# A change to a kernel

A Trainium2 kernel in raw Bass. Each change is traced through the code before it is run; then its result is given, and at the end why.

## The inputs

From the reference program:

~~~python
D_MODEL = 1024
BATCH = 1
SEQ = 512
DEPTH = 1
N_HEADS_A = 8
HEAD_DIM_A = 64
N_IDX_HEADS = 16
IDX_DIM = 64
TOPK_MAX = 256
N_HEADS_B = 8
QK_NOPE_DIM = 64
QK_ROPE_DIM = 32
V_DIM_B = 64
Q_LORA = 384
KV_LORA = 256
D_MIX = N_HEADS_A * HEAD_DIM_A + N_HEADS_B * V_DIM_B
D_FF = 2816
ROPE_THETA = 10000.0
EPS = 1e-6
Q_BLOCK = 128
PROJ_SIZES = (
    N_HEADS_A * HEAD_DIM_A,
    HEAD_DIM_A,
    HEAD_DIM_A,
    N_IDX_HEADS * IDX_DIM,
    IDX_DIM,
    N_IDX_HEADS,
    Q_LORA,
    KV_LORA,
    QK_ROPE_DIM,
)
D_PROJ = sum(PROJ_SIZES)
CTX_LEN = 256
GRID_W = 64
D_CONV = 1024
CONV_W = 3
N_Q_HEADS = 8
N_KV_HEADS = 2
HEAD_DIM = 128
GROUP = N_Q_HEADS // N_KV_HEADS
N_MOD = 9
Q_W = N_Q_HEADS * HEAD_DIM
KV_W = N_KV_HEADS * HEAD_DIM
PIECE_WIDTHS = (D_CONV, D_CONV, D_CONV, Q_W, KV_W, KV_W, 2 * D_MODEL)
D_IN = int(sum(PIECE_WIDTHS))
SPLITS = tuple(int(s) for s in np.cumsum(PIECE_WIDTHS)[:-1])
_drawn_inputs = setup_inputs
def setup_inputs(seed=0):
    out = dict(first_inputs(seed))
    for name, value in second_inputs(seed + 1).items():
        if name != "x":
            out[name + "_2"] = value
    return out
def setup_inputs(seed=0):
    import zlib
    import numpy as np
    out = dict(_drawn_inputs(seed))
    spreads = {}
    factors = {'g_q_lat': 5.279,
     'g_kv_lat': 3.717,
     'ctx_2': 8.0,
     'c_ctx_2': 3.475,
     'b_mod_2': 2.702,
     'norm1_g_2': 3.57,
     'norm3_g_2': 3.589,
     'q_norm_g_2': 8.0,
     'k_norm_g_2': 8.0}
    for name, (base, spread) in spreads.items():
        noise = np.random.default_rng([zlib.crc32(name.encode()), seed]).standard_normal(out[name].shape)
        drawn = base * np.exp(spread * noise) if base else spread * noise
        out[name] = __import__('jax').numpy.asarray(drawn.astype(out[name].dtype))
    for name, factor in factors.items():
        out[name] = (out[name] * factor).astype(out[name].dtype)
    return out
~~~

## The kernel

This version passes the check below. Parts that the changes do not touch are left out, as marked.

~~~python
import concourse.bass as bass
from concourse import mybir
from contextlib import ExitStack
P = 128
F32 = mybir.dt.float32
F32R = mybir.dt.float32r
ACT = mybir.ActivationFunctionType
ALU = mybir.AluOpType
AX = mybir.AxisListType
ds = bass.ds
T, TC, D, DFF = 512, 256, 1024, 2816
KD = D // P
# ... lines 13 to 21 left out
IDX_HEADS, TOPK = 16, 128
# ... lines 23 to 25 left out
W_IN_TILES = ([("qi", j, 640 + j * P) for j in range(8)] + [("misc", 0, None), ("kv", 0, 512)]
# ... lines 27 to 37 left out
class Count:
    def __init__(self, sem):
        self.sem, self.n, self.turn = sem, 0, 0
    def inc(self, ins):
        self.n += 1
        return ins.then_inc(self.sem, 1)
    def settle(self, eng, ins):
        self.inc(ins)
        eng.wait_ge(self.sem, self.turn + self.n)
def build(nc, inp, out):
    ctx = ExitStack()
    with ctx:
        def sb(name, shape, dt=F32, st=ctx):
            return st.enter_context(nc.sbuf_tensor(name, shape, dt))
        def sem(name):
            return ctx.enter_context(nc.semaphore(name))
# ... lines 54 to 59 left out
        NLF = sb("NLF", [P, KD, T + TC], F32, nf)
        nf.close()
        NL = sb("NL", [P, KD, T + TC], F32R)
# ... lines 63 to 65 left out
        RAW = [sb(f"RAW{s}", [P, SLOT]) for s in range(2)]
# ... lines 67 to 69 left out
        WH = [sb(f"WH{s}", [P, SLOT], F32R) for s in range(2)]
        WL = [sb(f"WL{s}", [P, SLOT], F32R) for s in range(2)]
# ... lines 72 to 76 left out
        SAR, VAR = sb("SAR", [P, 2, T + TC], F32R, sr), sb("VAR", [P, 2, T + TC], F32R, sr)
        sr.close()
        SA = sb("SA", [P, 2, T + TC])
        VA = sb("VA", [P, 2, T + TC])
        RB = sb("RB", [P, T])
# ... lines 82 to 86 left out
        RT = sb("RT", [P, 3 * NT])
# ... lines 88 to 98 left out
        OUTB = sb("OUTB", [P, NT, D], F32, late)
        late.close()
        MW = [sb(f"MW{s}", [P, KD // 2, 2 * P], F32, ff) for s in range(2)]
# ... lines 102 to 115 left out
        VAP = sb("VAP", [P, NT, 2, P], F32, a1)
# ... lines 117 to 119 left out
        PERM = NLF[:, 0:2, T:T + TC].rearrange("p a (b c) -> p a b c", b=2)
        M8 = sb("M8", [P, 8], F32, a1)
        WI = sb("WI", [P, NT, IDX_HEADS], F32, a1)
# ... lines 123 to 149 left out
        B = [PS[:, i * 512:(i + 1) * 512] for i in range(8)]
        G, U, CG, CU = (B[0], B[2]), (B[1], B[3]), (B[4], B[6]), (B[5], B[7])
# ... lines 152 to 166 left out
        x_sq, x_rms = sem("x_sq"), sem("x_rms")
        first_loaded, first_hi, first_lo = sem("first_loaded"), sem("first_hi"), sem("first_lo")
        norm_lo2 = sem("norm_lo2")
# ... lines 170 to 176 stand in the diff
        ix_hi, ix_split = sem("ix_hi"), sem("ix_split")
        v_zero, v_mm, v_out = sem("v_zero"), sem("v_mm"), sem("v_out")
        pj_rope, pj_y, pj_cos, pj_sw, pj_rot = (sem(f"pj_{c}") for c in ("rope", "y", "cos", "sw", "rot"))
# ... lines 180 to 213 left out
        def loaded(b0, u, i=0):
            return i * 32 + 16 * sum(dmas[(b0 + u) % 2:b0 + u + 1:2])
# ... lines 216 to 232 left out
        MACC = RB[:, :].rearrange("p (v c) -> p v c", v=2)
        PAIR0 = {0: 0, 8: 4, 12: 6, 20: 10, 24: 12, 30: 15, 38: 19, 42: BOTH, 50: BOTH + 4, 54: BOTH + 6, 62: BOTH + 10,
                 66: BOTH + 12}
        assert M0["ffn3"] + NF + 8 == 2 * MOD_PAIRS
        def vectors(m0):
            return 2 if PAIR0[m0] < BOTH else 1
        def flipped(m0):
            return CXIN[:, 1:2, :] if m0 >= M0["ffn3"] else VA[:, :, T:T + TC]
# ... lines 241 to 264 left out
        def wait(eng, s, value):
            if value is not None:
                eng.wait_ge(s, value)
        VF, SF = VA[:, :, :].rearrange("p a t -> p (a t)"), SA[:, :, :].rearrange("p a t -> p (a t)")
        norms = []
        class Norm:
            def __init__(self, src, n, tok, gain, dst=None, shift=None, ready=None, early=False, rows=False):
                self.src, self.n, self.tok, self.gain, self.dst, self.shift = src, n, tok, gain, dst, shift
                self.ready = ready
                self.base, self.no = sum(m.n for m in norms if m.applied), sum(not m.rows for m in norms)
                self.rows, self.sq = rows, sum(m.n for m in norms if not m.rows)
# ... lines 276 to 278 left out
                self.lo, self.lo2 = sum(m.n - len(m.pooled) for m in norms if m.dst), sum(len(m.pooled) for m in norms)
                self.mm, self.acc = sum(m.sums for m in norms), sum(m.n - 2 for m in norms if m.early)
                self.low = sum(m.n for m in norms if m.dst)
                self.cols = tok // P
                self.dg = sum(m.cols for m in norms)
# ... lines 284 to 289 left out
        def scaled(m, k):
            return VF[:, (k % 3) * T:(k % 3 + 1) * T] if m.tok == T else VA[:, k % 2, T:T + TC]
# ... lines 292 to 297 left out
        def squares(m, k):
# ... lines 299 to 302 left out
            if m.tok < T:
                return SA[:, k % 2, T:T + TC]
            return VA[:, 0, 0:m.tok] if m.early and k == 0 else SA[:, k % 2, 0:m.tok]
        def x_src(k):
            return X[:, k, :]
        def n_dst(k):
            return NH[:, k, 0:T], NL[:, k, 0:T]
        def items_of(n):
            found = []
            for half, t in enumerate(W_IN_TILES[2 * n:2 * n + 2]):
                name, j = t[0], t[1]
                found += {"qi": [("rope", half, VA[:, half, 0:T])] if name == "qi" else None,
                          "qa": [("rope", half, QA[:, j, :])] if name == "qa" else None,
                          "misc": [("twice", half, VA[:, half, 0:T]), ("kr", half, None), ("wi", half, None)],
                          "kv": [("twice", half, KA[:, :]), ("va", half, None)], "lat": []}[name]
            return found
        ITEMS = [items_of(n) for n in range(10)]
        ITEM0 = [sum(len(x) for x in ITEMS[:n]) for n in range(11)]
# ... lines 321 to 329 stand in the diff
        NG = len(UNITS) // PER_GROUP
        def q_scores(u):
            kind, h, q = UNITS[u]
            keys = (q + 1) * P
            if kind == "b":
# ... lines 335 to 341 left out
        def qa_spare(j):
            return NL[64:128, 2 + 2 * (j % 2):4 + 2 * (j % 2), T:T + TC]
# ... lines 344 to 347 left out
        def pt_of(u):
            kind, h, q = UNITS[u]
            i = q if kind == "b" else h // 2
# ... lines 351 to 363 left out
        IX0 = {n: sum(2 * len(IN_W[m]) for m in IN_W if m < n) for n in range(6, 11)}
# ... lines 365 to 381 left out
        def low_of(j, q0, q1):
            if q0 == 1:
                return NL[:, 2 + j // 2, T + (j % 2) * P:T + (j % 2 + 1) * P]
# ... lines 385 to 396 left out
        def scaled_by(kind, u):
            return len([x for x in range(u + 1) if by_dve(x) == kind])
# ... lines 399 to 450 left out
        def modulated(which, src, tok, dst, ready, early=False, rows=False):
# ... lines 452 to 474 left out
        def q_bank(i):
            return (G, U)[i % 2][(q_b + i // 2) % 2]
# ... lines 477 to 495 left out
        def _(sp):
# ... lines 497 to 517 left out
            def gate_up(b0, n, wg, cg, wu, cu, m0=None):
                for b, j, s, _ in stage(sp, b0, n):
                    wait(sp, w_lo, after(b, -1))
# ... lines 521 to 525 left out
            def pairs(b0, n, w, k0, kn, c0, straight=False, m0=None):
                for b, j, s, _ in stage(sp, b0, n, straight):
                    if b0 == ba_b and j < 2:
                        sp.wait_ge(at2_s, 16 * (j + 1))
                    wait(sp, w_lo, after(b, -1))
# ... lines 531 to 536 left out
            def ffn(stages, wg, cg, wu, cu, wd, last=False, name=None):
                k0, m0 = 0, M0.get(name)
                for c, (kn, (bg, bd)) in enumerate(zip(CHUNKS, stages)):
                    gate_up(bg, kn, wg, cg + k0 * P, wu, cu + k0 * P, m0)
                    m1 = None if m0 is None else m0 + kn
                    m1 = None if last_mods(name, c) == 1 else m1
                    pairs(bd, KD // 2, wd, k0, kn, 0, last and c == 2, m1)
                    m0 = None if m1 is None or last_mods(name, c) == 2 else m1 + KD // 2
# ... lines 545 to 553 stand in the diff
                    for c0, width, at in (MISC if name == "misc" else ((c, P, 0),)):
                        sp.dma_start(raw[:, half, :, at:at + width],
                                     w_in[:, c0:c0 + width].rearrange("(k p) n -> p k n", p=P)).then_inc(w_loaded[s], 16)
                if n == 1:
                    sp.wait_ge(pe_done, w_in_b)
                    sp.wait_ge(mod_s, 8 * M0["ffn2"])
                    sp.dma_start(TA[:, :, :], inp["rope64"]).then_inc(a_loaded, 16)
                    for j in range(4):
                        sp.dma_start(TB[32 * j:32 * j + 32, :, :], inp["rope96"][64:96]).then_inc(a_loaded, 16)
# ... lines 563 to 568 stand in the diff
                             w_ukv[k * P:(k + 1) * P].rearrange("p (h c) -> p h c", h=HB)[:, :, 64:128])\
                    .then_inc(w_loaded[s], 16)
# ... lines 571 to 576 stand in the diff
                    for c0, c1, at in ((64, 96, 256), (0, 64, 0)):
                        sp.dma_start(RAW[s][:, k * 384 + at:k * 384 + at + 4 * (c1 - c0)]
                                     .rearrange("p (h c) -> p h c", h=4), rows[:, :, c0:c1]).then_inc(w_loaded[s], 16)
                for k in range(2):
# ... lines 581 to 622 left out
            def exchanged(done):
                for r in range(0, P, 32):
                    sp.dma_start(MX[r:r + 32, :, :], VA[r ^ 32:(r ^ 32) + 32, :, 0:T]).then_inc(done, 16)
# ... lines 626 to 645 left out
        def _(pe):
# ... lines 647 to 684 left out
            def norm_spread(m, banks_free):
                wait(pe, psum_free, banks_free)
# ... lines 687 to 698 left out
            def begin(b):
# ... lines 700 to 703 left out
                wait(pe, psum_free, after(b, -1))
            def tile(outs, wt, xs, kn, ready=None, m=None, between=None):
                for k in range(kn):
# ... lines 707 to 709 left out
                    if m is not None:
                        (o,), ((xh, xl),) = outs, xs
                        pe.wait_ge(norm_hi, m.low + k + 1)
# ... lines 713 to 725 left out
            def tiles(outs, wt, xs, kn, ready=None, m=None, within=None, halves=None, between=None):
# ... lines 727 to 729 left out
                for i, k in enumerate(ks):
# ... lines 731 to 736 left out
                    if m is not None:
                        pe.wait_ge(norm_hi, m.low + k + 1)
# ... lines 739 to 823 left out
            xb = [[[G[s][:, :]] for s in range(2)], [[U[s][:, :]] for s in range(2)]]
            xcb = [[[G[s][:, :], CG[s][:, 0:TC]] for s in range(2)], [[U[s][:, :], CU[s][:, 0:TC]] for s in range(2)]]
            XS = [part(NH, NL, 0, T)]
            XCS = XS + [part(NH, NL, T, T + TC)]
            HS = [part(HH, HL, 0, T)]
            HCS = HS + [part(HH, HL, T, T + TC)]
            def ffn(stages, m, h0, xs, hs, banks, last=False):
                for c, (kn, (bg, bd)) in enumerate(zip(CHUNKS, stages)):
# ... lines 832 to 841 left out
            x_spread(NT - 1)
            busy(8)
            ffn(ffn1, norm1, H0["ffn1"], XS, HS, xb)
            norm(norm_mix, w_in_b)
# ... lines 846 to 851 stand in the diff
                        pe.wait_ge(rope_out, i - 1)
                    o = B[4 + i % 2]
# ... lines 854 to 866 stand in the diff
                        p = {"twice": 2, "kr": 3}[kind]
                        last = pe.matmul(o[:, :], PERM[:, p // 2, p % 2, :], src, start=True, stop=True)
                    last.then_inc(rope_mm, 1)
            def values(t):
# ... lines 871 to 876 left out
                for k in range(2):
                    xh, xl = (z[:, (3, 7)[k], t * P:(t + 1) * P] for z in (NH, NL))
# ... lines 879 to 883 left out
            def index_pair(n):
                if n == 0:
                    pe.wait_ge(ix_split, 17)
                    pe.wait_ge(rope_out, ITEM0[5])
                if n == IX0[8] + 2:
                    pe.wait_ge(rope_out, ITEM0[10])
                if n == N1:
                    pe.wait_ge(psum_free, v_b)
                for i in (n, n + 1):
                    wait(pe, ix_relu, ix_bank_free(i))
# ... lines 894 to 902 left out
            for n in range(10):
# ... lines 904 to 920 left out
                if n == 0:
                    last = tiles(((G[s][:, :],), (U[s][:, :],)), wt, XS, KD, m=norm_mix)
                for half in range(len(W_IN_TILES[2 * n:2 * n + 2])) if n else ():
                    last = tile(((G, U)[half][s][:, :],), lambda k: wt(half, k), XS, KD, between=index_between(half))
# ... lines 925 to 931 stand in the diff
            def three(o, wh, wl, xh, xl, first, final):
                pe.matmul(o, wh, xh, start=first, stop=False)
                pe.matmul(o, wh, xl, start=False, stop=False)
                return pe.matmul(o, wl, xh, start=False, stop=final)
            def rope_product(n):
# ... lines 937 to 940 left out
                for k in range(3):
                    c = k * 384 + 256
                    wh, wl = (z[s][:, c:c + P] for z in (WH, WL))
                    last = three(B[6][:, :], wh, wl, NH[:, k, 0:T], NL[:, k, 0:T], k == 0, k == 2)
                last.then_inc(pj_rope, 1)
            def key_product(n, p):
# ... lines 947 to 949 left out
                elif n:
                    pe.wait_ge(pj_key_out, 2)
                elif p:
                    pe.wait_ge(ix_relu, len(INDEX))
                o = key_bank(n, p)
                for k in range(2):
                    c = 1152 + k * 256 + p * P
                    last = three(o[:, :], WH[s][:, c:c + P], WL[s][:, c:c + P],
                                 NH[:, (3, 7)[k], 0:T], NL[:, (3, 7)[k], 0:T], k == 0, k == 1)
                last.then_inc(pj_key, 1)
            def query_product(n, p):
# ... lines 961 to 963 left out
                elif n:
                    pe.wait_ge(pj_query_out, 4 * n - 2)
                for k in range(3):
                    c = k * 384 + p * P
                    wh, wl = (z[s][:, c:c + P] for z in (WH, WL))
                    last = three(B[5 + p][:, :], wh, wl, NH[:, k, 0:T], NL[:, k, 0:T], k == 0, k == 2)
# ... lines 970 to 1028 left out
            def values_step(j, t):
# ... lines 1030 to 1043 left out
                ins = pe.matmul(value_bank(g)[:, c0:T], v, pt_half(x)[:, t, c0:T], start=x == 0 and t == 0, stop=x == 1 and last)
                if last:
                    ins.then_inc(at_p, 1)
# ... lines 1047 to 1134 left out
            def key_sums():
                for i in range(2 * KVC):
# ... lines 1137 to 1142 left out
                    pe.matmul(o, ones[:, :], SA[:, h, at], start=True, stop=True).then_inc(hk_mm, 1)
# ... lines 1144 to 1246 left out
        def _(act):
            def split(s, at, b, cols=SLOT):
                act.wait_ge(w_loaded[1 - s], at)
                wait(act, pe_done, after(b, 0))
                act.activation(WH[1 - s][:, 0:cols], RAW[1 - s][:, 0:cols], ACT.Copy).then_inc(w_hi, 1)
# ... lines 1252 to 1274 left out
            def norm_high(m, k0=0, k1=None):
                if m.dst:
                    for k in range(k0, k1 or m.n):
# ... lines 1278 to 1281 left out
                        if m.shift:
                            ins = act.activation(m.dst(k)[0], scaled(m, k), ACT.Identity, bias=m.shift(k))
                        else:
                            ins = act.activation(m.dst(k)[0], scaled(m, k), ACT.Copy)
                        ins.then_inc(norm_hi, 1)
# ... lines 1287 to 1291 left out
            def ctx_work(j):
# ... lines 1293 to 1301 left out
                if 0 < j < 3:
                    for n in (2 * j - 2, 2 * j - 1):
                        act.wait_ge(ctx_tp, n + 1)
                        act.activation(CX[:, (n % 2) * 4:(n % 2) * 4 + 4, (n // 2) * P:(n // 2 + 1) * P],
                                       B[6 + n % 2][:, :].rearrange("p (f c) -> p f c", f=4), ACT.Copy).then_inc(ctx_out, 1)
            def gate_up(b0, n, tok, func=ACT.Silu, ahead=False, high=None):
                for b, j, s, at in stage(act, b0, n, high is not None, lead=2 if ahead else 0):
# ... lines 1309 to 1313 left out
                    wait(act, psum_free, after(b, -1))
                    if tok > T:
                        act.activation(SA[:, s, T:tok], CG[s][:, 0:tok - T], func)
                    act.activation(SA[:, s, 0:T], G[s][:, :], func).then_inc(gate_done, 1)
# ... lines 1318 to 1341 left out
            def out_copied(k):
                act.wait_ge(ot_done, k + 1)
                act.activation(OUTB[:, :, k * P:(k + 1) * P], B[4 + k % 3][:, :].rearrange("p (t c) -> p t c", t=NT),
                               ACT.Copy).then_inc(ot_out, 1)
            def ffn(stages, tok, m, ahead=True):
                for c, (kn, (bg, bd)) in enumerate(zip(CHUNKS, stages)):
                    ctx = m is norm_x1
                    gate_up(bg, kn, tok, ahead=ahead and c == 0, high=norm_c1 if ctx and c == 1 else None)
# ... lines 1350 to 1360 left out
            for h in range(2):
                act.wait_ge((first_loaded, w_loaded[0])[h], 16)
                ins = act.activation(WH[0][:, h * D:(h + 1) * D], RAW[0][:, h * D:(h + 1) * D], ACT.Copy)
                ins.then_inc((first_hi, w_hi)[h], 1)
            norm_high(norm1)
            act.wait_ge(v_loaded, 16)
            for v, name in enumerate(("c", "c_ctx")):
# ... lines 1368 to 1371 left out
            def index_relu(n):
                act.wait_ge(ix_mm, n + 1)
                wait(act, ix_acc, ix_slot_free(n))
                keys = (INDEX[n][0] + 1) * P
                act.activation(ix_relu_slot(n)[:, 0:keys], B[IX_BANK[n]][:, 0:keys], ACT.Relu).then_inc(ix_relu, 1)
            for n in range(10):
# ... lines 1378 to 1380 left out
                if n == 8:
                    act.activation(warm[:, :], eps[:, :], ACT.Sqrt)
                    act.wait_ge(rope_out, ITEM0[10])
                    norm_squares(norm_q, 0, 2)
                elif n == 9:
                    norm_squares(norm_q, 2, 3)
                for i in range(IX0.get(n, 0), IX0.get(n + 1, 0) if n in IN_W else 0):
                    index_relu(i)
                for i, half in enumerate(COPIED[n], COPY0[n]):
# ... lines 1390 to 1399 stand in the diff
            norm_squares(norm_kv, 1, 2)
            norm_high(norm_q, 0, 2)
            norm_root(norm_kv)
            norm_high(norm_q, 2, 3)
            def rope_copied(n):
# ... lines 1405 to 1407 left out
                act.activation(rope_y_of(n), B[6][:, :], ACT.Copy).then_inc(pj_y, 1)
            for n in range(N1, len(INDEX)):
# ... lines 1410 to 1413 left out
                for t in range(NT):
                    if n == VALUES_AT[t]:
# ... lines 1416 to 1420 left out
                        act.activation(o[:, :, 0, 0:64], v[:, :, 0, :], ACT.Copy)
                        act.activation(o[:, :, 1, 64:128], v[:, :, 1, :], ACT.Copy).then_inc(v_out, 1)
# ... lines 1423 to 1425 left out
            def queries_copied(n, p):
                act.wait_ge(pj_query, 2 * n + p + 1)
                for i in (2 * p, 2 * p + 1):
                    if n:
                        act.wait_ge(at_s, 4 * i + 4)
                    act.activation(QB[half_rows(i), i, :], B[5 + p][half_rows(i), :], ACT.Copy).then_inc(pj_query_out, 1)
# ... lines 1432 to 1439 left out
            def normalised(u):
# ... lines 1441 to 1443 left out
                act.activation(p, p, ACT.Copy, scale=stat(DEN, u)).then_inc(at_r, 1)
            def turned(u):
# ... lines 1446 to 1450 left out
                act.activation(pt_of(u), B[2 + u % 2][:, 0:keys].rearrange("p (s q) -> p s q", q=P), ACT.Copy)\
                    .then_inc(at_c, 1)
            def heads(g):
# ... lines 1454 to 1456 left out
                act.activation(o, i, ACT.Copy).then_inc(at_h, 1)
# ... lines 1458 to 1489 left out
            act.activation(RB[:, :], B[4][:, :], ACT.Copy).then_inc(f_rb, 1)
# ... lines 1491 to 1513 left out
            for h in range(KVC):
                act.activation(SA[:, h, 0:T], KXB[h], ACT.Square).then_inc(hk_sq, 1)
            for h in range(KVC):
                act.activation(SA[:, h, T:T + TC], KCB[h], ACT.Square).then_inc(hk_sq, 1)
            def q_high(i):
                act.wait_ge(hn_out, i + 1)
                act.activation(two(QT[:, i, :]), q_full(i), ACT.Copy).then_inc(hn_hi, 1)
            for b in range(q_b, v2_b):
# ... lines 1522 to 1531 left out
                for i in (2 * (b - q_b), 2 * (b - q_b) + 1):
                    if i >= 2:
                        act.wait_ge(hn_mm, i - 1)
                    act.activation(SA[:, i % 2, 0:T], q_bank(i), ACT.Square).then_inc(hn_sq, 1)
            def k_high(h):
                act.wait_ge(hk_out, h + 1)
                act.activation(KT[:, h, :], KTF[:, h, :], ACT.Copy).then_inc(hk_hi, 1)
# ... lines 1539 to 1553 left out
            def turned2(u):
                n = u // 4
                for x in range(2):
# ... lines 1557 to 1559 left out
                    act.activation(pt2_of(n, x, u % 4),
                                   B[4 + x][:, 0:3 * P].rearrange("p (t q) -> p t q", q=P),
                                   ACT.Copy).then_inc(at2_c, 1)
            def heads2(n):
                act.wait_ge(at2_v, n + 1)
                g, q = n // NT, n % NT
                act.activation(NH[:, g * 4:g * 4 + 4, q * P:(q + 1) * P],
                               o_bank(n)[:, :].rearrange("p (h q) -> p h q", h=4), ACT.Copy).then_inc(at2_h, 1)
            for u in range(1 - AHEAD, len(UNITS2)):
# ... lines 1569 to 1572 left out
                if SPLIT_AT <= u < SPLIT_AT + 8 and (u - SPLIT_AT) % 2 == 0:
# ... lines 1574 to 1576 left out
                    act.activation(WH[s][:, at], RAW[s][:, at], ACT.Copy).then_inc(w_hi if i == 3 else w_part, 1)
# ... lines 1578 to 1593 left out
            act.activation(OUTB[:, 1, :], OUTB[:, 1, :], ACT.Copy, scale=RT[:, 1:2]).then_inc(out_ready[1], 1)
        @block.vector
        def _(dve):
            own = Count(dve_s)
            def split(s, b, cols=SLOT):
                dve.wait_ge(w_hi, b + 2)
                dve.tensor_tensor(WL[1 - s][:, 0:cols], RAW[1 - s][:, 0:cols], WH[1 - s][:, 0:cols].bitcast(F32),
                                  ALU.subtract).then_inc(w_lo, 1)
# ... lines 1602 to 1609 left out
            def norm_scaled(m, k):
# ... lines 1611 to 1616 left out
                dve.scalar_tensor_tensor(out=o, in0=m.src(k), scalar=m.gain(k), in1=norm_bank(m)[:, 0:m.tok],
                                         op0=ALU.mult, op1=ALU.mult).then_inc(norm_x, 1)
            def norm_low(m, k):
                if k in m.pooled:
                    return
                dve.wait_ge(norm_hi, m.low + k + 1)
                h, l = m.dst(k)
                if m.shift:
                    ins = dve.scalar_tensor_tensor(out=l, in0=scaled(m, k), scalar=m.shift(k),
                                                   in1=h.bitcast(F32), op0=ALU.add, op1=ALU.subtract)
                else:
                    ins = dve.tensor_tensor(l, scaled(m, k), h.bitcast(F32), ALU.subtract)
                ins.then_inc(norm_lo, 1)
# ... lines 1630 to 1639 left out
            def mods(b0, j, s, m0):
# ... lines 1641 to 1644 left out
                if t == 0:
                    wait(dve, mod_z, None if isinstance(j, int) and j + m0 == 0 else j + m0)
                for k in range(KD // 2):
                    for v in range(nv):
                        n = nv * k + v
                        c = CV2[:, t * (KD // 2) + k, v:v + 1]
                        if n < nv and t == 0:
                            ins = dve.tensor_scalar(summed(m0)[:, v, :], MW[t][:, k, :], c, None, ALU.mult)
                        else:
                            dve.wait_ge(mod_s, j * 8 + (8 * m0 + (n - 1 if nv == 2 else 2 * n)))
                            ins = dve.scalar_tensor_tensor(out=summed(m0)[:, v, :], in0=MW[t][:, k, :], scalar=c,
                                                           in1=summed(m0)[:, v, :], op0=ALU.mult, op1=ALU.add)
                        ins.then_inc(mod_s, 2 // nv)
# ... lines 1658 to 1718 left out
            def gate_up(b0, n, tok, g0, h0, m0=None, low=None):
                for b, j, s, at in stage(dve, b0, n, low is not None, lead=2 if b0 in (ffn3[0][0], ffn2[0][0]) else 0):
# ... lines 1721 to 1736 left out
                    wait(dve, h_split, after(j + h0, -1))
                    if tok > T:
                        dve.tensor_tensor(VA[:, s, T:tok], SA[:, s, T:tok], CU[s][:, 0:tok - T], ALU.mult)
                    dve.tensor_tensor(VA[:, s, 0:T], SA[:, s, 0:T], U[s][:, :], ALU.mult).then_inc(psum_free, 1)
# ... lines 1741 to 1779 left out
            def out_scaled(k):
                dve.tensor_scalar(XG[:, k, :], X[:, k, :], vec("final", k), None, ALU.mult).then_inc(xg_done, 1)
            def ffn(stages, tok, name, by, by_ctx=None, last=False):
                g0, h0, m0 = G0[name], H0[name], M0.get(name)
                for c, (kn, (bg, bd)) in enumerate(zip(CHUNKS, stages)):
# ... lines 1785 to 1804 left out
            dve.tensor_tensor(WL[0][:, 0:D], RAW[0][:, 0:D], WH[0][:, 0:D].bitcast(F32), ALU.subtract).then_inc(first_lo, 1)
# ... lines 1806 to 1810 left out
            for q in range(4):
                fold = FOLD[:, 0:32]
                if q:
                    own.settle(dve, dve.tensor_tensor(fold, fold, ident[:, q * 32:q * 32 + 32], ALU.add))
                else:
                    own.settle(dve, dve.tensor_copy(fold, ident[:, 0:32]))
# ... lines 1817 to 1820 left out
            def index_sum(n):
# ... lines 1822 to 1825 left out
                wait(dve, ix_acc, ix_before(n))
                dve.scalar_tensor_tensor(out=acc, in0=ix_relu_slot(n)[:, 0:keys], scalar=WI[:, q, h:h + 1],
                                         in1=acc if ix_before(n) else CM[:, (NT - 1 - q) * P:T],
                                         op0=ALU.mult, op1=ALU.add).then_inc(ix_acc, 1)
            def select():
                for q in range(1, NT):
                    dve.wait_ge(ix_acc, IDX_HEADS if q == 1 else len(INDEX))
                    acc = BIAS[:, q - 1, 0:(q + 1) * P]
                    for r in range(TOPK // 8):
                        own.inc(dve.max(M8[:, :], acc))
                        n = own.n
                        yield
                        dve.wait_ge(dve_s, n)
                        own.inc(dve.match_replace(acc, M8[:, :], acc, 3 * NEG * 1e7))
                        n = own.n
                        yield
                        dve.wait_ge(dve_s, n)
                    own.settle(dve, dve.tensor_scalar(acc, acc, 2 * NEG * 1e7, NEG, ALU.is_gt, ALU.mult))
# ... lines 1844 to 1846 left out
                    next(selection, None)
            for n in range(10):
                b = w_in_b + n
                s = b % 2
# ... lines 1851 to 1857 stand in the diff
                    if n >= 8:
                        selected(1)
                if n == 9:
                    norm_inverse(norm_q)
                    selected(4)
                dve.wait_ge(pe_done, b + 1)
                for i, half in enumerate(COPIED[n], COPY0[n]):
# ... lines 1865 to 1875 stand in the diff
                        own.settle(dve, dve.tensor_tensor(VA[:, half, 0:T], y[:, :], TA[:, 0, :], ALU.mult))
                    if kind == "kr":
                        own.settle(dve, dve.tensor_tensor(KPE[64:96, :], y[64:96, :], TB[64:96, 0, :], ALU.mult))
                for half, t in enumerate(W_IN_TILES[2 * n:2 * n + 2]):
# ... lines 1880 to 1893 stand in the diff
                    if kind == "wi":
                        ins = dve.tensor_scalar(WI[:, :, :], turned[:, :, 96:96 + IDX_HEADS],
                                                float(IDX_HEADS * 64) ** -0.5, None, ALU.mult)
                    elif kind == "va":
                        dve.tensor_copy(VAP[:, :, 0, 0:64], turned[:, :, 64:128])
                        ins = dve.tensor_copy(VAP[:, :, 1, 64:128], turned[:, :, 64:128])
                    else:
# ... lines 1901 to 1907 stand in the diff
                    dve.wait_ge(rope_out, i + 1)
            norm_scaled(norm_q, 0)
            norm_scaled(norm_q, 1)
# ... lines 1911 to 1919 left out
            def rope_cos(n):
                dve.wait_ge(pj_y, n + 1)
                own.settle(dve, dve.tensor_tensor(RB[:, :], B[6][:, :], TB[:, 0, :], ALU.mult))
                dve.sem_inc(pj_cos, 1)
            def rope_sum(n):
# ... lines 1925 to 1928 left out
                own.settle(dve, dve.tensor_tensor(rotated_of(n), swap_bank(n)[:, :], TB[:, 1, :], ALU.mult))
                dve.tensor_tensor(rotated_of(n), rotated_of(n), RB[:, :], ALU.add).then_inc(pj_rot, 1)
            for n in range(N1 + 2, len(INDEX)):
                if n == SPLIT_PJ:
                    split(v_b % 2, v_b, PJ_COLS)
                elif n == ROPE_AT + 2:
                    rope_cos(0)
                elif n == SWAP_AT + 2:
# ... lines 1937 to 1951 left out
            def split_part(b, i):
                s, at = b % 2, slice(i * T, min((i + 1) * T, PJ_COLS if b == pj_b + 1 else SLOT))
                last = dve.tensor_tensor(WL[s][:, at], RAW[s][:, at], WH[s][:, at].bitcast(F32), ALU.subtract)
                if i == 3:
                    last.then_inc(w_lo, 1)
            def masked(u):
                kind, h, q = UNITS[u]
# ... lines 1959 to 1962 left out
                elif u == 1:
                    for i in range(4):
                        dve.wait_ge(pe_query[i], 16)
                bias = CM[:, (NT - 1 - q) * P:T] if kind == "b" or q == 0 else BIAS[:, q - 1, 0:keys]
                scale = float(96 if kind == "b" else 64) ** -0.5
# ... lines 1968 to 1970 left out
            def inverse(u):
# ... lines 1972 to 1974 left out
                else:
                    p = p_slot(u)[:, 0:(UNITS[u][2] + 1) * P]
                    own.settle(dve, dve.reciprocal(stat(DEN, u), stat(DEN, u)))
                    dve.tensor_scalar(p, p, stat(DEN, u), None, ALU.mult).then_inc(at_q, 1)
            def heads(g):
                dve.wait_ge(at_h, g + 1)
                i = value_bank(g)[:, :] if g < 4 else value_bank(g)[:, :].rearrange("p (h q) -> p h q", h=4)
                dve.tensor_tensor(heads_out(g, NL), i, heads_out(g, NH).bitcast(F32), ALU.subtract).then_inc(at_o, 1)
# ... lines 1983 to 2026 left out
            dve.memset(VA[:, :, 0:T + 2:T + 1], 0.0).then_inc(conv_s, 1)
            for b, j, s, at in stage(dve, conv_b, KD):
# ... lines 2029 to 2031 left out
                dve.tensor_tensor(VA[:, s, 1:T + 1], SA[:, s, 0:T], U[s][:, :], ALU.mult).then_inc(psum_free, 1)
                dve.wait_ge(psum_free, b + 1)
                o = M[:, ds(j, 1), :].rearrange("p a t -> p (a t)")
                for tap in range(3):
                    w = vecs[:, ds(j + (VEC["conv"][0] + tap * KD), 1)]
                    src = VA[:, s, tap:tap + T]
                    if tap == 0:
                        dve.tensor_scalar(o, src, w, None, ALU.mult).then_inc(conv_s, 1)
# ... lines 2040 to 2060 left out
            for b, j, s, at in stage(dve, gc_b, KD):
# ... lines 2062 to 2064 left out
                dve.tensor_tensor(M[:, ds(j, 1), :].rearrange("p a t -> p (a t)"), SA[:, s, 0:T], U[s][:, :],
                                  ALU.mult).then_inc(psum_free, 1)
# ... lines 2067 to 2085 left out
            for h in range(KVC):
                dve.wait_ge(hk_sq, h + 1)
                dve.tensor_scalar(VA[:, h, 0:T], KXB[h], vec("k_norm"), None, ALU.mult).then_inc(hk_z, 1)
            dve.wait_ge(hk_sq, 2 * KVC)
            for h in range(KVC):
                dve.tensor_scalar(KTF[:, h, 0:TC], KCB[h], vec("k_norm"), None, ALU.mult).then_inc(hk_z, 1)
            dve.wait_ge(hk_z, 2 * KVC)
            for b in range(q_b, v2_b):
# ... lines 2094 to 2103 left out
                for i in (2 * n, 2 * n + 1):
                    dve.wait_ge(hn_sq, i + 1)
                    dve.tensor_scalar(VA[:, i % 2, 0:T], q_bank(i), vec("q_norm"), None, ALU.mult).then_inc(hn_z, 1)
                dve.wait_ge(hn_z, 2 * n + 2)
                dve.sem_inc(psum_free, 1)
            def maximum2(u):
# ... lines 2110 to 2116 left out
                dve.tensor_scalar(nm, nm, q_root(g, e, q), None, ALU.mult).then_inc(at2_m, 1)
# ... lines 2118 to 2138 left out
            def normalised2(u):
# ... lines 2140 to 2143 left out
                dve.tensor_scalar(p, p, d, None, ALU.mult).then_inc(at2_r, 1)
# ... lines 2145 to 2150 left out
            for u in range(len(UNITS2)):
                normalised2(u)
                if SPLIT_AT < u <= SPLIT_AT + 8 and (u - SPLIT_AT) % 2 == 1:
# ... lines 2154 to 2156 left out
                    ins = dve.tensor_tensor(WL[s][:, at], RAW[s][:, at], WH[s][:, at].bitcast(F32), ALU.subtract)
                    if i == 3:
                        ins.then_inc(w_lo, 1)
# ... lines 2160 to 2165 left out
            for b, j, s, at in stage(dve, ba_b, KD // 2, True):
# ... lines 2167 to 2172 left out
                for half in range(2):
                    dve.wait_ge(dve_s, own.n)
# ... lines 2175 to 2183 left out
            for t in (0, 2, 3):
                ins = dve.tensor_scalar(OUTB[:, t, :], OUTB[:, t, :], RT[:, t:t + 1], None, ALU.mult)
                ins.then_inc(out_ready[t], 1)
        @block.gpsimd
        def _(pool):
            def hidden(b0, n, tok, g0):
                for b, j, s, _ in stage(pool, b0, n):
# ... lines 2191 to 2193 left out
                    pool.tensor_copy(h, VA[:, s, 0:tok]).then_inc(pool_s, 1)
                    pool.wait_ge(pool_s, j + (g0 + 1))
                    pool.tensor_tensor(l, VA[:, s, 0:tok], h.bitcast(F32), ALU.subtract).then_inc(h_split, 1)
# ... lines 2197 to 2200 left out
            def branch(b0, h_to, l_to, y0):
                for b, j, s, _ in stage(pool, b0, KD // 2, True):
                    pool.wait_ge(psum_free, b + 1)
                    for half in range(2):
                        t = 2 * j + half
                        pool.tensor_copy(h_to[:, t, :], VA[:, half, 0:T]).then_inc(y_part, 1)
# ... lines 2207 to 2222 left out
            def lows(m):
                for k in m.pooled:
                    pool.wait_ge(norm_hi, m.low + k + 1)
                    h, l = m.dst(k)
                    pool.tensor_tensor(l, scaled(m, k), h.bitcast(F32), ALU.subtract).then_inc(norm_lo2, 1)
# ... lines 2228 to 2235 left out
            for i in range(9):
                n, half = divmod(i, 2)
                pool.wait_ge(rope_out, ITEM0[n] + half + 1)
# ... lines 2239 to 2247 left out
                else:
                    pool.tensor_tensor(KIL[:, :], y, hi.bitcast(F32), ALU.subtract).then_inc(ix_split, 1)
# ... lines 2250 to 2252 left out
            pool.wait_ge(rope_out, ITEM0[10])
# ... lines 2254 to 2259 left out
            for j in range(4):
                pool.tensor_copy(qa_high(j), two_halves(QA[:, j, :])).then_inc(qa_hi, 1)
                pool.wait_ge(qa_hi, j + 1)
                pool.tensor_tensor(two_halves(QAR[:, j, :]), two_halves(QA[:, j, :]), qa_high(j).bitcast(F32),
                                   ALU.subtract).then_inc(qa_lo, 1)
            high = NL[:, 6:8, T:T + TC]
            pool.tensor_copy(high[0:64], two_halves(KA[0:64, :])).then_inc(ka_hi, 1)
# ... lines 2267 to 2307 left out
def _constants():
    import numpy as np
    f32 = np.float32
    def rope(dim):
# ... lines 2312 to 2358 left out
~~~

## The check

Each version is built for the chip and then run in the instruction-level simulator with its race detector on. The run must end, and the outputs must be finite and agree with the reference within bounds. A version can fail by a data race, a semaphore race, a deadlock, NaN or inf, wrong values, a read of memory that it has not written, or a refusal by the build. The simulator fills memory that was never written with NaN and refuses most reads of bytes that still belong to an earlier tile.

## Change 1, to the kernel above

~~~diff
--- before.py
+++ after.py
@@ -170,7 +170,7 @@
         out_r = sem("out_r")
         xg_done, ot_done, ot_out, out_ready = sem("xg_done"), sem("ot_done"), sem("ot_out"), [sem(f"out_ready{t}") for t in range(NT)]
         rope_y, rope_mm, rope_out = sem("rope_y"), sem("rope_mm"), sem("rope_out")
-        rope_low, perm_r = sem("rope_low"), sem("perm_r")
+        rope_x = [sem(f"rope_x{half}") for half in range(2)]
         lat_out = sem("lat_out")
         a_loaded = sem("a_loaded")
         ix_mm, ix_relu, ix_acc = sem("ix_mm"), sem("ix_relu"), sem("ix_acc")
@@ -321,9 +321,15 @@
         COPIED = [[h for h, t in enumerate(W_IN_TILES[2 * n:2 * n + 2]) if t[0] != "lat"] for n in range(10)]
         COPY0 = [sum(len(x) for x in COPIED[:n]) for n in range(11)]
         ROPES = [x[0] == "rope" for found in ITEMS for x in found]
-        PERMR = NL[:, 6, T:T + P]
-        def rope_parts(i, half):
-            return SAR[:, half, 0:T], (SAR, VAR)[half][:, :, T:T + TC]
+        TURNS = [not x for x in ROPES]
+        def exchanged_of(half):
+            return (SA, VA)[half][:, :, T:T + TC]
+        def done_items(n, half):
+            return ITEM0[n] + len([x for x in ITEMS[n] if x[1] <= half])
+        def rope_turn(i, half):
+            return len([x for x in sum(ITEMS, [])[:i + 1] if x[0] == "rope" and x[1] == half])
+        def by_two(x):
+            return x.rearrange("p (a t) -> p a t", a=2)
         UNITS = [("b", h, q) for h in range(HB) for q in range(NT)] + \
             [("a", h, q) for q in range(NT) for h in (*range(0, HA, 2), *range(1, HA, 2))]
         PER_GROUP = 8
@@ -545,9 +551,18 @@
                     k0 += kn
             ffn(ffn1, inp["w1_gate"][0], 0, inp["w1_up"][0], 0, inp["w1_down"][0], name="ffn1")
             w_in, w_uq, w_ukv = inp["w_in"][0], inp["w_uq"][0], inp["w_ukv"][0]
+            def rope_exchanged(n):
+                for half, y in enumerate(COPIED[n]):
+                    if W_IN_TILES[2 * n + y][0] in ("qi", "qa"):
+                        sp.wait_ge(rope_y, COPY0[n] + half + 1)
+                        for r in range(0, P, 32):
+                            sp.dma_start(exchanged_of(y)[r:r + 32],
+                                         by_two(SA[r ^ 32:(r ^ 32) + 32, y, 0:T])).then_inc(rope_x[y], 16)
             for n in range(10):
                 b = w_in_b + n
                 s = b % 2
+                if n >= 3:
+                    rope_exchanged(n - 3)
                 sp.wait_ge(w_lo, b - 1)
                 raw = RAW[s][:, :].rearrange("p (h k c) -> p h k c", h=2, k=KD)
                 for half, (name, j, c) in enumerate(W_IN_TILES[2 * n:2 * n + 2]):
@@ -563,6 +578,7 @@
                     sp.dma_start(PERM, inp["perms"].rearrange("p (a b) c -> p a b c", a=2)).then_inc(a_loaded, 16)
                     sp.dma_start(CM[:, :], inp["causal"]).then_inc(a_loaded, 16)
             s = v_b % 2
+            rope_exchanged(7)
             sp.wait_ge(w_lo, v_b - 1)
             for k in range(2):
                 sp.dma_start(RAW[s][:, k * 512:(k + 1) * 512].rearrange("p (h c) -> p h c", h=HB),
@@ -571,6 +587,7 @@
             for n in range(2):
                 b = pj_b + n
                 s = b % 2
+                rope_exchanged(8 + n)
                 sp.wait_ge(w_lo, b - 1)
                 for k in range(3):
                     rows = w_uq[k * P:(k + 1) * P, n * 384:(n + 1) * 384].rearrange("p (h c) -> p h c", h=4)
@@ -846,6 +863,9 @@
             def items(n, i0=0, i1=None):
                 for i, (kind, half, _) in list(enumerate(ITEMS[n], ITEM0[n]))[i0:i1]:
                     y = COPY0[n] + COPIED[n].index(half)
+                    if kind == "rope":
+                        assert y % 2 == half
+                        continue
                     src = SA[:, y % 2, 0:T]
                     pe.wait_ge(rope_y, y + 1)
                     if i >= 2:
@@ -854,13 +874,6 @@
                     if kind in ("wi", "va"):
                         for t in range(NT):
                             last = pe.transpose(o[:, t * P:(t + 1) * P], src[:, t * P:(t + 1) * P], ident[:, :])
-                    elif kind == "rope":
-                        assert y % 2 == half
-                        pe.wait_ge(rope_low, sum(ROPES[:i + 1]))
-                        high, low = rope_parts(i, half)
-                        pe.matmul(o[:, :], PERMR, high, start=True, stop=False)
-                        last = pe.matmul(o[:, :].rearrange("p (a t) -> p a t", a=2), PERMR, low,
-                                         start=False, stop=True)
                     else:
                         if kind == "twice":
                             pe.matmul(B[6 + i % 2][:, :], PERM[:, 0, 1, :], src, start=True, stop=True)
@@ -925,7 +938,6 @@
                     if half == 0:
                         if n == 1:
                             pe.wait_ge(a_loaded, 16 * A_LOADS)
-                            pe.wait_ge(perm_r, 1)
                         if len(W_IN_TILES[2 * n:2 * n + 2]) == 2:
                             items(n - 1, 0, 2)
                 last.then_inc(pe_done, 1)
@@ -1390,10 +1402,9 @@
                     if i == COPY0[n]:
                         act.wait_ge(pe_done, b + 1)
                     if i >= 2:
-                        done = [ITEM0[m] + len([x for x in ITEMS[m] if x[1] <= h]) for m in range(10) for h in COPIED[m]]
-                        act.wait_ge(rope_mm, done[i - 2])
-                    to = SAR if W_IN_TILES[2 * n + half][0] in ("qi", "qa") else SA
-                    act.activation(to[:, i % 2, 0:T], (G, U)[half][b % 2][:, :], ACT.Copy).then_inc(rope_y, 1)
+                        done = [done_items(m, h) for m in range(10) for h in COPIED[m]]
+                        act.wait_ge(rope_out, done[i - 2])
+                    act.activation(SA[:, i % 2, 0:T], (G, U)[half][b % 2][:, :], ACT.Copy).then_inc(rope_y, 1)
                 if n == 9:
                     norm_root(norm_q)
                     norm_squares(norm_kv, 0, 1)
@@ -1851,7 +1862,6 @@
                 if n == 0:
                     split(s, b)
                     dve.wait_ge(a_loaded, 16 * A_LOADS)
-                    dve.tensor_copy(PERMR, PERM[:, 0, 0, :]).then_inc(perm_r, 1)
                     own.settle(dve, dve.memset(VAP[:, :, :, :], 0.0))
                 for i in range(IX0.get(n, 0), IX0.get(n + 1, 0) if n in IN_W else 0):
                     index_sum(i)
@@ -1865,11 +1875,6 @@
                     dve.wait_ge(rope_y, i + 1)
                 for i, (kind, half, _) in enumerate(ITEMS[n], ITEM0[n]):
                     y = (G, U)[half][s]
-                    if kind == "rope":
-                        high, low = rope_parts(i, half)
-                        dve.tensor_tensor(low, y[:, :].rearrange("p (a t) -> p a t", a=2),
-                                          high.bitcast(F32).rearrange("p (a t) -> p a t", a=2), ALU.subtract)\
-                            .then_inc(rope_low, 1)
                     if kind in ("rope", "twice"):
                         wait(dve, ix_split, split_of(n - 1, half) if n else None)
                     if kind == "rope":
@@ -1880,14 +1885,16 @@
                     if t[0] == "lat":
                         own.settle(dve, dve.tensor_copy(CQ[:, t[1], :], (G, U)[half][s][:, :]))
                         dve.sem_inc(lat_out, 1)
-                wait(dve, rope_low, sum(ROPES[:ITEM0[n + 1]]) or None)
                 dve.sem_inc(psum_free, 1)
                 if n < 9:
                     split(1 - s, b + 1, SLOT // 2 if n >= 7 else SLOT)
                 if n >= 8:
                     selected(3 if n == 8 else 2)
                 for i, (kind, half, dst) in enumerate(ITEMS[n], ITEM0[n]):
-                    dve.wait_ge(rope_mm, i + 1)
+                    if kind == "rope":
+                        dve.wait_ge(rope_x[half], 64 * rope_turn(i, half))
+                    else:
+                        dve.wait_ge(rope_mm, sum(TURNS[:i + 1]))
                     o = B[4 + i % 2]
                     if kind in ("wi", "va"):
                         turned = o[:, :].rearrange("p (t c) -> p t c", c=P)
@@ -1901,7 +1908,11 @@
                         r, tab = (slice(64, 96), TB) if kind == "kr" else (slice(0, P), TA)
                         if kind == "twice":
                             own.settle(dve, dve.tensor_tensor(VA[:, half, 0:T], B[6 + i % 2][:, :], TA[:, 0, :], ALU.mult))
-                        own.settle(dve, dve.tensor_tensor(RB[r, :], o[r, :], tab[r, 1, :], ALU.mult))
+                        if kind == "rope":
+                            ins = dve.tensor_tensor(by_two(RB[:, :]), exchanged_of(half), by_two(tab[:, 1, :]), ALU.mult)
+                        else:
+                            ins = dve.tensor_tensor(RB[r, :], o[r, :], tab[r, 1, :], ALU.mult)
+                        own.settle(dve, ins)
                         a, d = (KPE[r, :], KPE[r, :]) if kind == "kr" else (VA[r, half, 0:T], dst)
                         ins = dve.tensor_tensor(d, a, RB[r, :], ALU.add)
                     ins.then_inc(rope_out, 1)
~~~

### Trace

1. The hunks in order.
 - Semaphores: `rope_low` and `perm_r` go; `rope_x[0]` and `rope_x[1]` arrive.
 - Helpers: `PERMR` and `rope_parts` go. `TURNS`, `exchanged_of` (SA or VA, columns T:T+TC), `done_items`, `rope_turn` and `by_two` arrive.
 - SP: `rope_exchanged` issues four 32-partition DMAs per rope tile, at n>=3 for n-3, then for 7, 8 and 9.
 - PE: rope items are skipped, and the `perm_r` wait goes.
 - ACT: copies go to SA only, and wait on `rope_out` rather than `rope_mm`.
 - DVE: the PERMR copy, the low parts and the `rope_low` wait go. Rope items wait on `rope_x`, others on `sum(TURNS[:i+1])`. The sine product reads the exchanged copy.

2. Item numbering. n=0..3 hold two qi tiles each, so items 0..7 are rope. n=4 gives twice, kr, wi, twice, va, items 8..12, and `ITEM0[5]`=13. Four qa items follow, 13..16. ACT at n=8 executes `act.wait_ge(rope_out, ITEM0[10])` before any copy of that stage, so all items must come from stages up to 7, as otherwise the base would hang. `rope_exchanged(8)` and `(9)` therefore find no rope tile.

3. `rope_mm` count. PE now executes `continue` before its increment for rope. Items 8..12 increment it to 1..5, and DVE waits for `sum(TURNS[:9])`=1 up to `sum(TURNS[:13])`=5. These agree.

4. `rope_x` count. Each rope tile adds 4*16=64. Item 0 (half 0) waits 64, item 2 waits 128, item 6 waits 256; item 1 (half 1) waits 64 on the other semaphore. Can a later tile's increments fill an earlier wait? The next DMA for a half waits `rope_y` of copy i+2, and ACT makes that copy only after `rope_out` reaches `done[i]`, which DVE raises after the 64-multiple wait. The Trainium skill's DMA page (DMA: Bandwidth & Descriptors) says that only the full increment shows the data landed, and that two DMAs in flight may mix counts; here the wait is for all four in full, with no further turn in flight.

5. Does the DMA read the tile that ACT wrote? ACT writes `SA[:, i % 2, 0:T]`; SP reads `SA[r^32.., y, 0:T]` after `rope_y >= COPY0[n]+half+1`, where `half` enumerates the copied tiles and y is the real half. `assert y % 2 == half` on PE still ties copy index parity to the real half. For n=0 the waits are 1 and 2; for n=3, 7 and 8.

6. Overwrite of SA. Copy i=2 waits `done[0]`=1, i=3 waits `done[1]`=2. Copy 10 (after misc and kv are copies 8 and 9) waits `done[8]`=8+3=11, so twice, kr and wi of half 0 have all been finished by DVE, each after PE's `rope_mm`. Copy 11 waits 13. PE reads and DMA reads are both covered.

7. Overwrite of the exchanged region. DVE's RB product is settled, then the add raises `rope_out`. The next exchange on that half is behind that value through ACT. The DMA's SA source is columns 0:T and its target columns T:T+TC, so they are disjoint; VA[:, half, 0:T] written by DVE is disjoint too.

8. Earlier owners of T:T+TC. norm_mix's `scaled` uses VF slots 512..1023 and 1024..1535, overlapping VA[:, :, T:]. Readers are ACT, DVE and Pool. The first exchange follows `rope_y`, which follows `pe_done` of stage 0, whose products read both NH and NL, which exist only after those reads. The wait lines for the lows inside `tiles` are left out. The SA squares of norm_mix lie in columns 0:T, outside these regions. The old rope code also wrote these same regions, in SAR and VAR, at this phase. Index relu slots are left out and cannot be checked.

9. Later owners. norm_q's squares wait for `rope_out` 17, and its scaling runs on DVE after all items. This closes.

10. Is there a cycle between SP and DVE? DVE's items of n wait for SP at trip n+3. SP must first pass trip n+2: `w_lo >= w_in_b+n+1`. `split(s, b)` waits `w_hi >= b+2`, so it handles block b+1 and leaves `w_lo` at b+2. DVE in trip n calls `split(1 - s, b + 1)`, block n+2, before its items. For n=0: block 2 is loaded by SP trip 2, before any exchange; SP trip 3 then issues exchange 0 after `rope_y` 1 and 2, which need only `pe_done` of stage 0. No circle.

11. Middle trip, n=4. Block 6 is loaded in SP trip 6 after exchange 3, whose `rope_y` 7 and 8 need `rope_out` 5 and 6 from DVE trip 2. DVE then waits `rope_mm`, raised in PE stage 5, whose block 5 was split in DVE trip 3. PE's own `rope_out` waits i-1 are 7..11, all of earlier items. It advances.

12. Last trips. DVE trip 7 splits block 9, loaded in SP trip 9 after exchange 6. Its items, if rope, wait for exchange 7, which comes after the loop and before `w_lo >= v_b-1`. That exchange needs only stage 7's `rope_y`, which ACT reaches before its n=8 wait for 17. Where ACT's own split stands relative to that wait is left out, but the base has the same dependence of `rope_out` on DVE's split. PE's wait for 17 in stage 8 is also met.

13. Removed waits. `rope_low` guarded DVE's asynchronous PSUM read before `psum_free`; that read is gone, and `y*TA` is settled. ACT's read of the bank is covered by `rope_y` on DVE. `perm_r` only guarded PERMR; PE still waits `a_loaded` for PERM. DVE waits `a_loaded` at n=0 before using TA. PE's skipped bank waits concern banks that rope items no longer touch.

14. Legality and shape. Each DMA moves [32,2,256] to [32,2,256], with partitions in dim 0 only. The DVE product is [128,2,256] for all three operands, fp32 in SBUF, each starting at partition 0.

15. Values. Does r^32 equal `PERM[:, 0, 0, :]`? `_constants` is left out. A 64-wide rope with halves of 32 swaps exactly these blocks, and `exchanged(done)` uses the same exchange for the other rope. A sign held in the permutation instead of the table would be lost; no printed line shows one.

16. Weighing. No ordering fault is found. The riskiest new access is the SP write into the exchanged halves, closed by `act.wait_ge(rope_out, done[i - 2])` and the 64-multiple wait. The remaining risk is the unseen sign in the permutation and unseen users of T:T+TC. The forecast is a pass.

Verdict before the run: it passes the check (chance of passing: 84 in 100).

### Result

The version passed the check. It also gave the right result on a Trainium2 chip.

## Why change 1 passed

A near version failed with a semaphore race:

~~~text
SemaphoreRace: DVE (I-13558) waits for semaphore $150 rope_x >= 64, which can be met by SP (I-401) (incremented it to 16), SP (I-402) (incremented it to 32), SP (I-403) (incremented it to 48), SP (I-404) (incremented it to 64) and also by SP (I-406) (incremented it to 80), SP (I-407) (incremented it to 96), SP (I-408) (incremented it to 112), SP (I-409) (incremented it to 128): on hardware the wait may pass after either.
~~~

From that version to this one:

~~~diff
--- before.py
+++ after.py
@@ -171,5 +171,5 @@
         xg_done, ot_done, ot_out, out_ready = sem("xg_done"), sem("ot_done"), sem("ot_out"), [sem(f"out_ready{t}") for t in range(NT)]
         rope_y, rope_mm, rope_out = sem("rope_y"), sem("rope_mm"), sem("rope_out")
-        rope_x = sem("rope_x")
+        rope_x = [sem(f"rope_x{half}") for half in range(2)]
         lat_out = sem("lat_out")
         a_loaded = sem("a_loaded")
@@ -327,4 +327,6 @@
         def done_items(n, half):
             return ITEM0[n] + len([x for x in ITEMS[n] if x[1] <= half])
+        def rope_turn(i, half):
+            return len([x for x in sum(ITEMS, [])[:i + 1] if x[0] == "rope" and x[1] == half])
         def by_two(x):
             return x.rearrange("p (a t) -> p a t", a=2)
@@ -556,5 +558,5 @@
                         for r in range(0, P, 32):
                             sp.dma_start(exchanged_of(y)[r:r + 32],
-                                         by_two(SA[r ^ 32:(r ^ 32) + 32, y, 0:T])).then_inc(rope_x, 16)
+                                         by_two(SA[r ^ 32:(r ^ 32) + 32, y, 0:T])).then_inc(rope_x[y], 16)
             for n in range(10):
                 b = w_in_b + n
@@ -1891,5 +1893,5 @@
                 for i, (kind, half, dst) in enumerate(ITEMS[n], ITEM0[n]):
                     if kind == "rope":
-                        dve.wait_ge(rope_x, 64 * sum(ROPES[:i + 1]))
+                        dve.wait_ge(rope_x[half], 64 * rope_turn(i, half))
                     else:
                         dve.wait_ge(rope_mm, sum(TURNS[:i + 1]))
~~~

The easiest place to break is the wait on the exchange. One stage issues eight DMAs on SP, four for each half, and the second half waits only for its own `rope_y`, so both groups can be in flight together. The near version counted them all on one `rope_x`. Its message shows DVE's wait for 64 met by the increments to 16 through 64, or by those to 80 through 128 from the next group. The two groups are likely the two halves of the first stage, since the message gives no tile. The 64 could then stand while a block of the first half is still missing. The rule is in the message, and the Trainium skill's page "DMA: Bandwidth & Descriptors" gives its ground: DMAs finish independently, and two in flight on one semaphore mix their counts.

Here `.then_inc(rope_x[y], 16)` and `dve.wait_ge(rope_x[half], 64 * rope_turn(i, half))` give each half its own count. Within a half, the next group needs the `rope_y` of copy i+2. ACT makes that copy only after `act.wait_ge(rope_out, done[i - 2])`, and DVE raises `rope_out` after the 64-multiple wait. So each wait needs all four DMAs of its turn, and no later turn can add to them. The same chain keeps the SA source and the exchanged target from being overwritten early.

The trace in hindsight. Step 4 decided it: 4*16=64 per turn, items 0, 2 and 6 waiting for 64, 128 and 256 on half 0, and no further turn of that half in flight. It is the reason the near version's message confirms. Step 8 left the lows inside `tiles` and the index relu slots unseen. Step 12 left ACT's own split unseen and placed PE's wait for 17 "in stage 8" by guess, as the placing of the index pairs is left out. Step 15 guessed that the permutation is a plain exchange of 32-row blocks without a sign. The correct values, in the simulator and on the chip, settle step 15. The simulator pass finds no race or deadlock from the unseen users in steps 8 and 12, though it does not identify their lines.

To carry over. When a matmul or other single producer is replaced by several DMAs counted on one semaphore, check that every increment a wait does not count is ordered after that wait or after the increments that it counts; groups that may be in flight together need separate semaphores where a wait counts only one of them.
